# A change to a kernel

A Trainium2 kernel in raw Bass. Each change is traced through the code before it is run; then its result is given, and at the end why.

## The inputs

From the reference program:

~~~python
D_MODEL = 1024
BATCH = 1
SEQ = 4096
DEPTH = 1
DEC_BATCH = 8
DEC_SEQ = 16
PAST_LEN = 1024
CHUNK = 64
PLE_DIM = 256
H_A = 8
DK = 64
DV = 64
W_A = H_A * DV
QKV_A = 2 * H_A * DK + H_A * DV
CONV_W = 4
H_B = 8
D_B = 64
W_B = H_B * D_B
LEFT_CHUNKS = 8
BAND_PAST = LEFT_CHUNKS * CHUNK
MAX_REL = 128
N_REL = 2 * MAX_REL + 1
D_MIX = W_A + W_B
SPLIT_SIZES = (QKV_A, H_A, H_A, W_A, W_B, W_B, W_B, W_B)
D_PROJ = sum(SPLIT_SIZES)
EPS = 1e-6
kernel_name = 'hybrid_gdn_chunkband_streaming_step'
_drawn_inputs = setup_inputs
def setup_inputs(seed: int = 0) -> dict:
    key = jax.random.key(seed)
    ks = jax.random.split(key, 24)
    f32 = jnp.float32
    def nrm(k, shape, s):
        return jax.random.normal(k, shape, f32) * s
    wc = min(BAND_PAST, PAST_LEN)
    dt = jnp.exp(jax.random.uniform(ks[12], (DEPTH, H_A), f32, math.log(1e-3), math.log(1e-1)))
    return {
        'x_prompt': nrm(ks[0], (BATCH, SEQ, D_MODEL), 1.0),
        'x_sample': nrm(ks[1], (DEC_BATCH, DEC_SEQ, D_MODEL), 1.0),
        'state_conv': nrm(ks[2], (DEPTH, DEC_BATCH, CONV_W - 1, QKV_A), 1.0),
        'state_gdn': nrm(ks[3], (DEPTH, DEC_BATCH, H_A, DK, DV), 0.3),
        'cache_k': nrm(ks[4], (DEPTH, DEC_BATCH, wc, H_B, D_B), 1.0),
        'cache_v': nrm(ks[5], (DEPTH, DEC_BATCH, wc, H_B, D_B), 1.0),
        'p_prompt': nrm(ks[6], (DEPTH, BATCH, SEQ, PLE_DIM), 1.0),
        'p_sample': nrm(ks[7], (DEPTH, DEC_BATCH, DEC_SEQ, PLE_DIM), 1.0),
        'ln_g': 1.0 + nrm(ks[8], (DEPTH, D_MODEL), 0.05),
        'w_in': nrm(ks[9], (DEPTH, D_MODEL, D_PROJ), D_MODEL ** -0.5),
        'conv_w': nrm(ks[10], (DEPTH, CONV_W, QKV_A), CONV_W ** -0.5),
        'a_log': jnp.log(jax.random.uniform(ks[11], (DEPTH, H_A), f32, 1.0, 16.0)),
        'dt_bias': dt + jnp.log(-jnp.expm1(-dt)),
        'gdn_norm_g': 1.0 + nrm(ks[13], (DEPTH, DV), 0.05),
        'q_norm_g': 1.0 + nrm(ks[14], (DEPTH, D_B), 0.05),
        'k_norm_g': 1.0 + nrm(ks[15], (DEPTH, D_B), 0.05),
        'rel_bias': nrm(ks[16], (DEPTH, H_B, N_REL), 0.5),
        'w_out': nrm(ks[17], (DEPTH, D_MIX, D_MODEL), D_MIX ** -0.5),
        'w_ple_proj': nrm(ks[18], (DEPTH, PLE_DIM, D_MODEL), PLE_DIM ** -0.5),
        'ple_norm_g': 1.0 + nrm(ks[19], (DEPTH, D_MODEL), 0.05),
        'w_ple_gate': nrm(ks[20], (DEPTH, D_MODEL, D_MODEL), D_MODEL ** -0.5),
    }
def setup_inputs(seed=0):
    import zlib
    import numpy as np
    out = dict(_drawn_inputs(seed))
    spreads = {}
    factors = {'cache_k': 2.782,
     'gdn_norm_g': 3.034,
     'q_norm_g': 8.0,
     'rel_bias': 5.279,
     'ple_norm_g': 3.501}
    for name, (base, spread) in spreads.items():
        noise = np.random.default_rng([zlib.crc32(name.encode()), seed]).standard_normal(out[name].shape)
        drawn = base * np.exp(spread * noise) if base else spread * noise
        out[name] = jnp.asarray(drawn.astype(out[name].dtype))
    for name, factor in factors.items():
        out[name] = (out[name] * factor).astype(out[name].dtype)
    return out
~~~

## The kernel

This version passes the check below. Parts that the changes do not touch are left out, as marked.

~~~python
from contextlib import ExitStack
import concourse.bass as bass
import numpy as np
from concourse import mybir
F32 = mybir.dt.float32
F32R = mybir.dt.float32r
ACT = mybir.ActivationFunctionType
ALU = mybir.AluOpType
AX = mybir.AxisListType
P = 128
EPS = 1e-6
class Phase:
# ... lines 13 to 15 left out
    def sb(self, name, shape, dt=F32):
        return self.stack.enter_context(self.nc.sbuf_tensor(name, shape, dt))
    def ps(self, name, shape, dt=F32):
        return self.stack.enter_context(self.nc.psum_tensor(name, shape, dt))
    def sem(self, name):
        self.sems.append(self.nc.alloc_semaphore(name=name))
        return self.sems[-1]
# ... lines 23 to 28 left out
    for sem, value in regs:
# ... lines 30 to 43 left out
def load_weight(sp, k, stages, rows, there, lo_ok):
    if k >= len(stages):
        sp.wait_ge(lo_ok, k - len(stages) + 1)
    sp.dma_start(stages[k % len(stages)], rows).then_inc(there[k], 16)
def weight_hi(e, k, stages, hi, there, hi_ok):
    e.wait_ge(there[k], 16)
    e.activation(hi[k], stages[k % len(stages)], ACT.Copy).then_inc(hi_ok, 1)
def weight_lo(v, k, stages, hi, lo, hi_ok, lo_ok):
    v.wait_ge(hi_ok, k + 1)
    v.tensor_tensor(lo[k], stages[k % len(stages)], hi[k].bitcast(F32), ALU.subtract).then_inc(lo_ok, 1)
def slot(n):
    return n // 32 * 32 + n % 2 * 16 + n % 32 // 2
def project_a(nc, d, s):
    D, KT, QKV = s.D, s.D // P, s.QKV
    TILES = s.SEQ // P + 1
    BLOCKS = s.SEQ // (2 * P)
    G = QKV // P
    HA, N, HALO, TAPS = s.HA, 2 * P, s.CONVW - 1, s.CONVW
    C = s.DV
    PARTS, PCOLS, ROWS_S = 4, 32, 3
    MIDDLE = BLOCKS // 2
    SAMPLE = 2 * MIDDLE + 2
# ... lines 66 to 72 stand in the diff
    HALVES = len(PIECES) // 2
    with ExitStack() as stack:
# ... lines 75 to 83 stand in the diff
        raw_s = [ph.sb(f"a_raw_s{i}", [P, P]) for i in range(ROWS_S)]
        raw = [ph.sb(f"a_raw{i}", [P, HALO + N]) for i in range(RING)]
        halo = ph.sb("a_halo", [P, G, HALO])
        act = [ph.sb(f"a_act{i}", [P, G, N]) for i in range(2)]
        kq = [ph.sb(f"a_kq{i}", [P, 512]) for i in range(2)]
        qsq = ph.sb("a_qsq", [P, PAIRS, N])
        ssq_rows = ph.sb("a_ssq_rows", [P, N])
        pair_ones = ph.sb("a_pair_ones", [P, 32])
        taps = ph.sb("a_taps", [P, TAPS, G])
        w_ab = ph.sb("a_w_ab", [P, KT, PCOLS])
        lnT = ph.sb("a_lnT", [P, KT])
        ident = ph.sb("a_ident", [P, P])
        ssq = ph.sb("a_ssq", [P, 2])
        var = ph.sb("a_var", [P, 2])
        rstd = ph.sb("a_rstd", [P, 2])
# ... lines 99 to 102 left out
        gate = ph.sb("a_gate", [2 * HA, N])
        gate_s = ph.sb("a_gate_s", [2 * HA, N])
        xa, na, u, en, ln_w, sp_, gc, beta = (ph.sb(f"a_{k}", [2 * HA, N]) for k in (
# ... lines 106 to 112 stand in the diff
        ln_in = ph.sem("a_ln_in")
        w_ab_in = ph.sem("a_w_ab_in")
# ... lines 115 to 119 left out
        rated = ph.sem("a_rated")
        w_in = [ph.sem(f"a_w_in{i}") for i in range(SLOTS)]
# ... lines 122 to 133 stand in the diff
        grp_ok = ph.sem("a_grp_ok")
        evac = ph.sem("a_evac")
# ... lines 136 to 144 left out
        rows_ok = ph.sem("a_rows_ok")
        rows_out = ph.sem("a_rows_out")
# ... lines 147 to 153 stand in the diff
        V_AB, S_AB = 10 + PARTS, 3
        stage = [act[1][:, :, :].rearrange("p g n -> p (g n)")[:, i * WIDEST:(i + 1) * WIDEST] for i in range(SLOTS)]
# ... lines 156 to 166 left out
        def sets_tiles(q):
            return [SAMPLE] if sets[q] is None else [t for t in tiles_of(sets[q]) if t != SAMPLE]
# ... lines 169 to 175 left out
        product_at = {(0, 2): [0, 1], (MIDDLE, 8): [SAMPLE]}
        for b in range(1, BLOCKS):
            for x, t in enumerate(t for t in tiles_of(b) if t != SAMPLE):
# ... lines 179 to 185 left out
        def lo_part(eng, m, done):
            k, a, b = PIECES[m]
            eng.wait_ge(w_hi_ok, m + 1)
            eng.tensor_tensor(w_lo[:, k, a:b], stage[m % SLOTS][:, 0:b - a], w_hi[:, k, a:b].bitcast(F32),
                              ALU.subtract).then_inc(done, 1)
        block = stack.enter_context(nc.Block())
# ... lines 192 to 204 stand in the diff
                e = f % 2
                for c2 in range(2):
# ... lines 207 to 209 left out
            def store_rows(b):
                sp.wait_ge(rows_ok, b + 1)
                for p in range(PAIRS):
                    sp.dma_start(d.ssqT[p::PAIRS, b * N:(b + 1) * N], ssq_rows[32 * p:32 * p + 2, :])\
# ... lines 214 to 220 left out
            def store_gates(q):
                sp.wait_ge(ab_v, V_AB * (q + 1))
                b, n, ok = sets[q], N // C, ab_stored
# ... lines 224 to 227 left out
                for x, there in ((gc[0:HA, :], d.gcC), (beta[HA:2 * HA, :], d.betaC)):
                    for e in range(2):
# ... lines 230 to 238 stand in the diff
                sp.dma_start(stage[m % SLOTS][:, 0:b - a], d.w_in[k * P:(k + 1) * P, a:b]).then_inc(w_in[m % SLOTS], 16)
                if m == 12:
                    sp.dma_start(w_ab[:, :, :], d.w_in[:, QKV:QKV + PCOLS].rearrange("(k p) c -> p k c", p=P)).then_inc(w_ab_in, 16)
                if m == 5:
                    with nc.allow_non_contiguous_dma(reason="small per-channel constants, once"):
                        for j in range(TAPS):
                            sp.dma_start(taps[:, j, :], d.conv_w[j, :].rearrange("(g p) -> p g", p=P)).then_inc(consts, 16)
# ... lines 246 to 256 stand in the diff
                    for f in range(4):
                        store_kq(b - 1, f)
# ... lines 259 to 266 stand in the diff
                            store_s(g)
                    if b and x == 1:
# ... lines 269 to 278 left out
            with nc.allow_non_contiguous_dma(reason="three columns, once"):
                sp.wait_ge(halo_ok, G * BLOCKS)
                sp.dma_start(d.lastT.rearrange("(g p) t -> p g t", p=P), halo[:, :, :]).then_inc(last_rows, 16)
# ... lines 282 to 288 stand in the diff
            for i in range(ROWS_S):
                sp.wait_ge(rows_s[i], 16 * (G // ROWS_S))
        @block.gpsimd
        def _(pool):
            identity(pool, ident, filled)
# ... lines 294 to 301 left out
            def norm(t):
                a = t % 2
                pool.wait_ge(ssq_ok, t + 1)
# ... lines 305 to 310 stand in the diff
                if n >= RING:
                    pool.wait_ge(conv, TAPS * (n - RING + 1))
# ... lines 313 to 317 left out
                pool.tensor_copy(halo[:, g, :], x[:, N:]).then_inc(halo_ok, 1)
            def query_squares(b):
                x = act[b % 2][:, 0:PAIRS, :]
                pool.wait_ge(silu, G * b + PAIRS)
# ... lines 322 to 328 stand in the diff
            for b in range(BLOCKS):
                ahead = list(tiles_of(b + 1))
                for g in range(G):
                    halos(b, g)
                    if b == 0 and g < HALVES // 2:
# ... lines 334 to 361 stand in the diff
                e.activation(w_hi[:, k, a:b], stage[m % SLOTS][:, 0:b - a], ACT.Copy).then_inc(w_hi_ok, 1)
# ... lines 363 to 365 left out
            def take_kq(b, f):
# ... lines 367 to 370 left out
                e.activation(kq[f % 2][:, :], psK[:, :], ACT.Copy).then_inc(kq_ok, 1)
            def take_rows(b):
                e.wait_ge(rows_ps, b + 1)
                if b:
                    e.wait_ge(rows_out, 16 * PAIRS * b)
# ... lines 376 to 385 stand in the diff
                    split_hi(0)
# ... lines 387 to 390 left out
            def gates(kind, q):
                at, n = V_AB * q + PARTS, N if sets[q] is not None else P
                if kind == "exp":
                    e.wait_ge(ab_v, at + 2)
                    e.activation(u[:, :], na[:, :], ACT.Exp).then_inc(ab_s, 1)
                    e.activation(en[:, :], xa[:, :], ACT.Exp, scale=-1.0).then_inc(ab_s, 1)
# ... lines 397 to 399 left out
            for b in range(BLOCKS):
                ahead = list(tiles_of(b + 1))
                for g in range(G):
                    n = G * b + g
                    e.wait_ge(grp_ok, n + 1)
                    if b == MIDDLE:
                        if g >= ROWS_S:
                            e.wait_ge(rows_s[g % ROWS_S], 16 * (g // ROWS_S))
                        e.activation(raw_s[g % ROWS_S][:, :], psG[g % 4][:, N:N + P], ACT.Copy).then_inc(evac_s, 1)
                    if n >= RING:
                        e.wait_ge(conv, TAPS * (n - RING + 1))
                        e.wait_ge(halo_ok, n - RING + 1)
                    e.activation(raw[n % RING][:, HALO:], psG[g % 4][:, 0:N], ACT.Copy).then_inc(evac, 1)
# ... lines 413 to 420 left out
                        take_rows(b - 1)
# ... lines 422 to 443 stand in the diff
                        gates(*step)
# ... lines 445 to 447 left out
            take_rows(BLOCKS - 1)
# ... lines 449 to 461 stand in the diff
                        weights_ready(pe, first + k + 1)
                    last = matmul3(nc, out, w_hi[:, k, cols], w_lo[:, k, cols], xT_hi[b % 2][:, k, 0:n],
                                   xT_lo[b % 2][:, k, 0:n], k == 0, k == KT - 1)
                return last
            def gate_product(t):
                b, a = place(t)
                q = sets.index(None) if t == SAMPLE else sets.index(b)
                at = slice(0, P) if t == SAMPLE else slice(a * P, (a + 1) * P)
                pe.wait_ge(full_ok, t + 1)
# ... lines 471 to 474 left out
                if b >= 2:
# ... lines 476 to 482 stand in the diff
                a, x = f // 2, act[b % 2]
# ... lines 484 to 494 left out
            def query_sums(b):
                pe.wait_ge(qsq_ok, b + 1)
                q = sets.index(min(b + 1, BLOCKS - 1))
                pe.wait_ge(ab_v, V_AB * q + PARTS)
# ... lines 499 to 506 stand in the diff
                pe.wait_ge(lo_ok, own[-1] + 1)
                for g in range(G):
# ... lines 509 to 516 left out
                    if b and g < 4:
                        keys_queries(b - 1, g)
# ... lines 519 to 529 stand in the diff
                keys_queries(BLOCKS - 1, f)
            query_sums(BLOCKS - 1)
        @block.vector
        def _(v):
# ... lines 534 to 536 left out
            v.memset(gate_s[:, :], 1.0).then_inc(cleared, 1)
            v.wait_ge(cleared, 4)
# ... lines 539 to 557 stand in the diff
                x = raw[n % RING]
                v.wait_ge(evac, n + 1)
# ... lines 560 to 566 left out
                v.tensor_scalar(out, x[:, 0:N], taps[:, 0, g:g + 1], None, ALU.mult).then_inc(conv, 1)
                for j in range(1, TAPS):
                    v.wait_ge(conv, done + j)
                    v.scalar_tensor_tensor(out, x[:, j:j + N], taps[:, j, g:g + 1], out, ALU.mult, ALU.add).then_inc(conv, 1)
            def gates(kind, q):
                at = V_AB * q + PARTS - 1
                n, sample = (P, True) if sets[q] is None else (N, False)
                if kind == "sum":
                    v.wait_ge(ab_ok, ab_done(q))
# ... lines 576 to 578 left out
                    v.tensor_scalar(xa[:, 0:n], psAB[0:2 * HA, 0:n], dt_b[:, :], None, ALU.add).then_inc(ab_v, 1)
                    for x in range(1, PARTS):
                        v.wait_ge(ab_v, V_AB * q + x)
                        v.tensor_tensor(xa[:, 0:n], xa[:, 0:n], psAB[PCOLS * x:PCOLS * x + 2 * HA, 0:n], ALU.add).then_inc(ab_v, 1)
# ... lines 583 to 657 left out
    v, g, e, sp = [], [], [], []
# ... lines 659 to 721 left out
    when, at, left = {}, {k: 0 for k in lists}, {k: 0.0 for k in lists}
# ... lines 723 to 739 left out
def project_b(nc, d, s):
    D, KT = s.D, s.D // P
    TILES = s.SEQ // P + 1
# ... lines 743 to 746 left out
    C, HA = s.DV, s.HA
    CHUNKS = (TILES - 1) * P // C
    CC = CHUNKS // GROUPS
    LEAD, XBUFS, BANKS, STAGES, PRE, FILL, LAG = 2, 2, 5, 2, 4, 6, 3
# ... lines 751 to 777 left out
    with ExitStack() as stack:
        ph = Phase(nc, stack)
# ... lines 780 to 782 left out
        x_full = [ph.sb(f"b_x_full{i}", [P, KT, P]) for i in range(2)]
        xT_hi = [ph.sb(f"b_xT_hi{i}", [P, KT, P], F32R) for i in range(XBUFS)]
        xT_lo = [ph.sb(f"b_xT_lo{i}", [P, KT, P], F32R) for i in range(XBUFS)]
        ROWS = 3
        rows = [ph.sb(f"b_rows{i}", [P, W]) for i in range(ROWS)]
# ... lines 788 to 813 left out
        x_in = [ph.sem(f"b_x_in{i}") for i in range(XBUFS)]
        hi_ok = ph.sem("b_hi_ok")
        lo_ok = ph.sem("b_lo_ok")
# ... lines 817 to 823 left out
        gained = ph.sem("b_gained")
# ... lines 825 to 863 left out
        def recurrence(eng, counter, tmp, n, j, first, last, made, col=None):
            N, U = matrices(n)
# ... lines 866 to 868 left out
            if col is not None:
                if j == 1 or j % COPIED == 0:
                    block = slice(j // COPIED * COPIED, (j // COPIED + 1) * COPIED)
                    eng.tensor_copy(col[:, :, :], N[:, :, block].rearrange("p i j -> p j i")).then_inc(counter, 1)
# ... lines 873 to 876 left out
            for x, (c0, c1) in enumerate(parts):
# ... lines 878 to 882 left out
                eng.tensor_tensor(t, U[:, c0:c1, j:j + 1].to_broadcast([P, c1 - c0, L]),
                                  factor.unsqueeze(1).to_broadcast([P, c1 - c0, L]), ALU.mult).then_inc(counter, 1)
# ... lines 885 to 895 left out
        def _(sp):
            def load_x(n):
                if n >= 2:
                    sp.wait_ge(lo_ok, n - 1)
                sp.dma_start(x_full[n % 2][:, :, :], d.xT[visits[n][0]]).then_inc(x_in[n % 2], 16)
# ... lines 901 to 907 left out
            def store(u):
                n, seg = units[u]
                if u in gains:
                    sp.wait_ge(gained, gains.index(u) + 1)
# ... lines 912 to 918 left out
            def solve(u):
                for step in plan["sp"].get(u, ()):
# ... lines 921 to 954 left out
                    else:
                        sp.wait_ge(v_beta, n + 1)
                        sp.wait_ge(g_beta, 2 * (n + 1))
                        U = matrices(n)[1]
# ... lines 959 to 993 left out
        def _(pool):
# ... lines 995 to 999 left out
            def solve(u):
                for step in plan["g"].get(u, ()):
                    kind, n, x = (step + (0, 0))[:3]
                    N, U = matrices(n)
# ... lines 1004 to 1026 left out
                    else:
                        rows_x = slice(C // 2 + 16 * x, C // 2 + 16 * (x + 1))
                        pool.wait_ge(g_rec, rec_total(C // 2, C, n))
                        pool.tensor_tensor(U[:, rows_x, :], U[:, rows_x, :],
                                           betal[:, n, rows_x].unsqueeze(2).to_broadcast([P, 16, C]), ALU.mult).then_inc(g_beta, 1)
            for u in range(-PRE, 0):
                solve(u)
            def rstd(i):
# ... lines 1035 to 1041 left out
            def gain(u):
# ... lines 1043 to 1045 left out
                pool.tensor_tensor(out, out, norm_g[:, g:g + 1, :].to_broadcast([P, H, DB]), ALU.mult).then_inc(gained, 1)
# ... lines 1047 to 1055 left out
        def _(e):
            def weight(seg, k):
# ... lines 1058 to 1061 left out
                e.activation(w_hi[SLOT[seg]][:, k, :], there, ACT.Copy).then_inc(w_hi_ok, 1)
            def split_hi(n):
                e.wait_ge(x_in[n % 2], 16 * (n // 2 + 1))
                if n >= XBUFS:
                    e.wait_ge(prod, ends[n - XBUFS] + 1)
                e.activation(xT_hi[n % XBUFS][:, :, :], x_full[n % 2][:, :, :], ACT.Copy).then_inc(hi_ok, 1)
            def solve(u):
                for step in plan["e"].get(u, ()):
# ... lines 1070 to 1081 left out
                    else:
                        N, U = matrices(n)
# ... lines 1084 to 1089 left out
                        e.activation(U[:, part, :], N[:, :, part].rearrange("p i c -> p c i"), ACT.Copy).then_inc(s_ut, 1)
                        if x == 3:
                            e.wait_ge(filled, 2)
                            e.wait_ge(s_ut, 5 * n + 4)
                            e.activation(U[:, :, :].rearrange("p a b -> p (a b)")[:, ::C + 1], ones[:, :], ACT.Copy).then_inc(s_ut, 1)
# ... lines 1095 to 1102 left out
            for u, (n, seg) in enumerate(units):
# ... lines 1104 to 1106 left out
                if u < HEADS:
                    if u:
                        e.wait_ge(ms_ok, u)
                    e.activation(head_sq[:, :], psP[u % BANKS][:, :], ACT.Square).then_inc(sq_ok, 1)
# ... lines 1111 to 1137 left out
        def _(v):
# ... lines 1139 to 1147 left out
            def solve(u):
                for step in plan["v"].get(u, ()):
                    kind, n, x = (step + (0, 0))[:3]
                    N, U = matrices(n)
# ... lines 1152 to 1200 left out
            def scaled(i):
# ... lines 1202 to 1226 left out
M_NEG, M_NEG_S, M_EYE, M_BASE, M_LEVEL, M_OWN = 0, 1, 2, 3, 4, 10
# ... lines 1228 to 1249 left out
def delta(nc, d, s):
# ... lines 1251 to 1258 left out
    with ExitStack() as stack:
        ph = Phase(nc, stack)
        def some(name, shape, n=BUFS):
            return [ph.sb(f"d_{name}{i}", shape) for i in range(n)]
        ident = ph.sb("d_ident", [P, P])
# ... lines 1264 to 1270 left out
        rows = ph.sb("d_rows", [3 * H, s.SEQ])
# ... lines 1272 to 1290 left out
        psB = ph.ps("d_psB", [P, W])
# ... lines 1292 to 1397 left out
        def _(g):
# ... lines 1399 to 1406 left out
            def scaled(t):
# ... lines 1408 to 1632 left out
def delta_sample(nc, d, s, cache):
# ... lines 1634 to 1638 left out
    G, TAPS, HALO = s.QKV // P, s.CONVW, s.CONVW - 1
    R = NS * HALO
    BANK = 512
    RQ = 2 * TS
# ... lines 1643 to 1663 left out
    with ExitStack() as stack:
        ph = Phase(nc, stack)
        masks = ph.sb("e_masks", [P, M_OWN + 1, P])
        ident = ph.sb("e_ident", [P, P])
# ... lines 1668 to 1685 left out
        ssq, var, rn = (ph.sb(f"e_{k}", [P, 2 * H]) for k in ("ssq", "var", "rn"))
# ... lines 1687 to 1690 left out
        KT = ph.sb("e_KT", [P, PAIRS, P])
# ... lines 1692 to 1694 left out
        T, P1 = dd, base
# ... lines 1696 to 1701 left out
        ps = [ph.ps(f"e_ps{i}", [P, BANK]) for i in range(8)]
# ... lines 1703 to 1797 left out
        def _(pe):
            pe.wait_ge(raw_in, 16 * RAW)
            for_g(pe, "ident")
            def transposes(bank, src):
                for p in range(PAIRS):
                    last = nc.tensor.transpose(ps[bank][:, p * P:(p + 1) * P], src(p), ident[:, :])
                last.then_inc(t_ok, 1)
# ... lines 1805 to 1870 left out
            for h in range(H):
                for q, bank in enumerate((2, 3, 5, 6)):
                    rows = slice(q * RQ, (q + 1) * RQ)
# ... lines 1874 to 2041 left out
def attend(nc, d, s):
# ... lines 2043 to 2051 left out
    with ExitStack() as stack:
        ph = Phase(nc, stack)
        KT = ph.sb("f_KT", [P, PAIRS, s.SEQ])
# ... lines 2055 to 2070 left out
        ident = ph.sb("f_ident", [P, P])
# ... lines 2072 to 2157 left out
        def _(e):
            def probabilities(a, h):
# ... lines 2160 to 2165 left out
                e.activation(prob[h % 4][:, 0:n], neg[h % 2][:, 0:n], ACT.Exp, scale=-1.0, bias=low[a.b][:, h:h + 1],
                             accum_out=total[a.b][:, h:h + 1]).then_inc(prob_ok, 1)
# ... lines 2168 to 2208 left out
        def _(pe):
# ... lines 2210 to 2227 left out
            def scores(a, pair):
# ... lines 2229 to 2233 left out
                for at in range(0, n * P, CHUNK):
                    end = min(at + CHUNK, n * P)
                    for e in range(2):
                        rows = slice(e * C, (e + 1) * C)
# ... lines 2238 to 2368 left out
class SampleCache:
    BUFS = 3
    def __init__(self, nc, stack, s):
        W, KT = s.HB * s.DB, s.BAND // P
        def sb(name, shape):
            return stack.enter_context(nc.sbuf_tensor(name, shape, F32))
        self.rows = sb("g_rows", [P, 2 * W])
# ... lines 2376 to 2388 left out
    def load_first(self, sp, d, s):
        W, C, TS = s.HB * s.DB, s.DB, s.DECT
        fresh = slice(s.SEQ, s.SEQ + P)
        sp.dma_start(self.rows[:, :], d.rows_b[fresh, W:3 * W]).then_inc(self.rows_in, 16)
# ... lines 2393 to 2398 left out
def attend_sample(nc, d, s, cache):
# ... lines 2400 to 2403 left out
    KT, KEYS = s.BAND // P, s.BAND + TS
# ... lines 2405 to 2410 left out
    with ExitStack() as stack:
        ph = Phase(nc, stack)
        ph.sems += cache.sems
        rows, zb, k, v_ = cache.rows, cache.zb, cache.k, cache.v
# ... lines 2415 to 2429 left out
        ident, anti = ph.sb("g_ident", [P, P]), ph.sb("g_anti", [P, P])
# ... lines 2431 to 2449 left out
        def _(sp):
# ... lines 2451 to 2454 left out
            with nc.allow_non_contiguous_dma(reason="a mask of eight columns, once"):
                sp.dma_start(heads[:, :], d.masks[:, M_OWN, 0:H]).then_inc(consts, 16)
# ... lines 2457 to 2475 left out
        def _(e):
            def copies(b):
                for i in range(PAIRS // 2):
# ... lines 2479 to 2481 left out
                    e.activation(kT[b % 2][:, 2 * i, 0:s.BAND], ps_k[0][:, :], ACT.Copy).then_inc(kT_even, 1)
# ... lines 2483 to 2503 left out
        def _(pe):
# ... lines 2505 to 2536 left out
            def turn_prob(b):
# ... lines 2538 to 2543 left out
                nc.tensor.transpose(turn[0:TS, KT * P:(KT + 1) * P], prob[:, KT * P:], ident[:, :]).then_inc(turn_ps, 1)
# ... lines 2545 to 2570 left out
        def _(v):
# ... lines 2572 to 2586 left out
            v.tensor_copy(bias[:, 0:far], bias[:, far:far + 1].to_broadcast([P, far])).then_inc(start_ok, 1)
# ... lines 2588 to 2635 left out
def combine(nc, d, s):
    D, KT = s.D, s.D // P
# ... lines 2638 to 2640 left out
    TILES = s.SEQ // P + 1
# ... lines 2642 to 2646 left out
    with ExitStack() as stack:
        ph = Phase(nc, stack)
# ... lines 2649 to 2664 left out
        squares = ph.sb("h_squares", [P, D], mybir.dt.bfloat16)
        ssq, var, rstd, exponent = (ph.sb(f"h_{k}", [P, 1]) for k in ("ssq", "var", "rstd", "exponent"))
        ident = ph.sb("h_ident", [P, P])
        psT = ph.ps("h_psT", [P, D])
# ... lines 2669 to 2677 left out
        x_in = ph.sem("h_x_in")
# ... lines 2679 to 2706 left out
        def rows(prompt, sample, a):
# ... lines 2708 to 2712 left out
        def _(sp):
# ... lines 2714 to 2716 left out
            def load_x(a):
                sp.dma_start(x[:, :], rows(d.x_p, d.x_s, a)).then_inc(x_in, 16)
            def load_p(a):
                sp.dma_start(p_in_rows[a.b][:, :], rows(d.p_p, d.p_s, a)).then_inc(p_in[a.b], 16)
# ... lines 2721 to 2733 left out
            def iteration(a):
# ... lines 2735 to 2743 left out
                sp.dma_start(rows(d.y_p, d.y_s, a), y[a.b][:, :]).then_inc(stored[a.b], 16)
            pipeline(sp, iteration)
            for b in range(2):
                sp.wait_ge(stored[b], 16 * (1 + (TILES + 1 - b) // 2))
        @block.gpsimd
        def _(g):
# ... lines 2750 to 2752 left out
            def iteration(a):
                waits_apart(g, (filled, 3), [(e_sq, a.t + 1)])
                g.tensor_scalar(var[:, :], ssq[:, :], 1.0 / D, EPS, ALU.mult, ALU.add).then_inc(e_var, 1)
                g.wait_ge(e_var, a.t + 1)
                g.tensor_tensor(rstd[:, :], var[:, :], exponent[:, :], ALU.pow).then_inc(e_rstd, 1)
            pipeline(g, iteration)
        @block.scalar
        def _(sc):
            def split_weight(k):
                weight_hi(sc, k, stages, parts_hi, w_in, w_hi_ok)
            def split_m(a):
                sc.wait_ge(mT_ps, a.t + 1)
                sc.activation(mT_hi[:, :, :], psT[:, :].rearrange("p (k n) -> p k n", k=MT), ACT.Copy).then_inc(m_hi, 1)
# ... lines 2766 to 2771 left out
            def iteration(a):
                sc.wait_ge(hT_ps, a.t + 1)
                sc.activation(hT_hi[:, :, :], psT[:, :].rearrange("p (k n) -> p k n", k=KT), ACT.Copy).then_inc(h_hi, 1)
                sc.wait_ge(pT_ps, a.t + 1)
                sc.activation(pT_hi[:, :, :], psE[:, 0:s.PLE].rearrange("p (k n) -> p k n", k=PT), ACT.Copy).then_inc(p_hi, 1)
# ... lines 2777 to 2781 left out
                sc.activation(squares[:, :], psE[:, :], ACT.Square, accum_out=ssq[:, :]).then_inc(e_sq, 1)
# ... lines 2783 to 2844 left out
        def _(v):
# ... lines 2846 to 2856 left out
            def split_m(a):
                low(mT_lo, mT_hi, psT[:, :], m_hi, m_lo, a)
            def residual(a):
                v.wait_ge(x_in, 16 * (a.t + 1))
# ... lines 2861 to 2872 left out
            def iteration(a):
                low(hT_lo, hT_hi, psT[:, :], h_hi, h_lo, a)
# ... lines 2875 to 2882 left out
                for n in range(HALVES):
                    v.scalar_tensor_tensor(e[:, half(n)], psE[:, half(n)], rstd[:, :], gain[:, half(n)], ALU.mult, ALU.mult)\
# ... lines 2885 to 2894 left out
class Dram:
# ... lines 2896 to 2906 stand in the diff
    d.gdn_g, d.q_g, d.k_g, d.rel = gdn_norm_g[0], q_norm_g[0], k_norm_g[0], rel_bias[0]
    d.w_out, d.w_ple, d.ple_g, d.w_gate = w_out[0], w_ple_proj[0], ple_norm_g[0], w_ple_gate[0]
    (y_p, y_s, conv_p, gdn_p, k_p, v_p, conv_s, gdn_s, k_s, v_s) = outs
    d.y_p, d.y_s = y_p[0], y_s.rearrange("b t c -> (b t) c")
    d.conv_p, d.conv_s = conv_p[0, 0], conv_s[0].rearrange("b t c -> (b t) c")
    d.gdn_p, d.gdn_s = gdn_p[0, 0], gdn_s[0]
    d.k_p, d.v_p = k_p[0, 0].rearrange("t h c -> t (h c)"), v_p[0, 0].rearrange("t h c -> t (h c)")
    d.k_s, d.v_s = k_s[0].rearrange("b t h c -> (b t) (h c)"), v_s[0].rearrange("b t h c -> (b t) (h c)")
    def scratch(name, shape):
        return nc.dram_tensor(name, shape, F32, kind="Internal").ap()
    T = s.SEQ + P
    d.gcT = scratch("gcT", [s.HA, T])
    d.betaT = scratch("betaT", [s.HA, T])
    NCH, NT = s.SEQ // s.DV, s.SEQ // P
    d.qkvB = scratch("qkvB", [NT // 2, P, s.QKV // P, 2 * P])
    d.kq = scratch("kq", [NCH, s.HA, 2, s.DV, s.DV])
    d.UQ = scratch("UQ", [2, s.DV, NT, s.HA, 2, s.DV])
    d.gcC, d.betaC, d.ketr = (scratch(k, [NCH, s.HA, s.DV]) for k in ("gcC", "betaC", "ketr"))
    d.krow, d.qrow = (scratch(k, [NCH, s.HA, s.DV]) for k in ("krow", "qrow"))
    d.gt = scratch("gt", [NCH, s.HA])
    d.ssqT = scratch("ssqT", [s.HA, s.SEQ])
    d.lastT = scratch("lastT", [s.QKV, s.CONVW - 1])
    d.rawT_s = scratch("rawT_s", [s.QKV, P])
    d.mixed = scratch("mixed", [T, 2 * s.HB * s.DB])
    d.xT = scratch("xT", [T // P + 1, P, s.D // P, P])
    d.masks = masks
    s.EXT = 3 * P
    d.rel_ext = scratch("rel_ext", [s.HB, s.EXT])
    d.rows_b = scratch("rows_b", [T, 5 * s.HB * s.DB])
    project_a(nc, d, s)
    project_b(nc, d, s)
    delta(nc, d, s)
    with ExitStack() as stack:
        cache = SampleCache(nc, stack, s)
        delta_sample(nc, d, s, cache)
# ... lines 2942 to 2947 stand in the diff
    s.DECB, s.DECT, _ = inputs["x_sample"].shape
    _, s.CONVW, s.QKV = inputs["conv_w"].shape
    s.HA = inputs["a_log"].shape[1]
    _, s.HB, s.NREL = inputs["rel_bias"].shape
    _, _, s.BAND, _, s.DB = inputs["cache_k"].shape
    s.PLE = inputs["p_prompt"].shape[-1]
    s.DV = inputs["gdn_norm_g"].shape[1]
    return s
INPUTS = ("x_prompt", "x_sample", "state_conv", "state_gdn", "cache_k", "cache_v", "p_prompt", "p_sample", "ln_g", "w_in",
          "conv_w", "a_log", "dt_bias", "gdn_norm_g", "q_norm_g", "k_norm_g", "rel_bias", "w_out", "w_ple_proj",
          "ple_norm_g", "w_ple_gate")
def kernel(**inputs):
    import concourse.bacc as bacc
    from concourse.bass_utils import run_bass_kernel_spmd
    s = sizes(inputs)
    keep = min(s.BAND, s.SEQ)
    outputs = [(1, s.SEQ, s.D), (s.DECB, s.DECT, s.D), (1, 1, s.CONVW - 1, s.QKV), (1, 1, s.HA, s.DV, s.DV),
               (1, 1, keep, s.HB, s.DB), (1, 1, keep, s.HB, s.DB), (1, s.DECB, s.CONVW - 1, s.QKV),
               (1, s.DECB, s.HA, s.DV, s.DV), (1, s.DECB, s.DECT, s.HB, s.DB), (1, s.DECB, s.DECT, s.HB, s.DB)]
    nc = bacc.Bacc("TRN2", target_bir_lowering=False, num_devices=1)
    arrays = {f"in_{name}": np.ascontiguousarray(inputs[name]) for name in INPUTS}
# ... lines 2969 to 2974 stand in the diff
~~~

## The check

Each version is built for the chip and then run in the instruction-level simulator with its race detector on. The run must end, and the outputs must be finite and agree with the reference within bounds. A version can fail by a data race, a semaphore race, a deadlock, NaN or inf, wrong values, a read of memory that it has not written, or a refusal by the build. The simulator fills memory that was never written with NaN and refuses most reads of bytes that still belong to an earlier tile.

## Change 1, to the kernel above

~~~diff
--- before.py
+++ after.py
@@ -66,7 +66,7 @@
     order = list(range(SAMPLE)) + [TILES - 1] + list(range(SAMPLE, TILES - 1))
     sets = list(range(MIDDLE + 1)) + [None] + list(range(MIDDLE + 1, BLOCKS))
     PAIRS = HA // 2
-    RING, SLOTS = 6, 7
+    RING, SLOTS, XBUFS = 6, 7, 3
     CUTS = [0, 3 * P, 6 * P, 9 * P, QKV]
     PIECES = [(k, CUTS[i], CUTS[i + 1]) for i in range(4) for k in range(KT)]
     WIDEST = max(b - a for k, a, b in PIECES)
@@ -75,9 +75,9 @@
         ph = Phase(nc, stack)
         w_hi = ph.sb("a_w_hi", [P, KT, QKV], F32R)
         w_lo = ph.sb("a_w_lo", [P, KT, QKV], F32R)
-        x_raw = [ph.sb(f"a_x{i}", [P, D]) for i in range(2)]
+        x_raw = ph.sb("a_x", [P, D])
         squares = ph.sb("a_squares", [P, D], mybir.dt.bfloat16)
-        x_full = [ph.sb(f"a_x_full{i}", [P, KT, P]) for i in range(2)]
+        x_full = [ph.sb(f"a_x_full{i}", [P, KT, P]) for i in range(XBUFS)]
         room = [N + P if b == MIDDLE % 2 else N for b in range(2)]
         xT_hi = [ph.sb(f"a_xT_hi{i}", [P, KT, room[i]], F32R) for i in range(2)]
         xT_lo = [ph.sb(f"a_xT_lo{i}", [P, KT, room[i]], F32R) for i in range(2)]
@@ -106,7 +106,7 @@
             "xa", "na", "u", "en", "ln_w", "softplus", "gc", "beta"))
         w, c = na, u
         nx, rx, g_, bden = sp_, c, ln_w, w
-        psT = ph.ps("a_psT", [P, KT * P])
+        psB = ph.ps("a_psB", [P, 512])
         psG = [ph.ps(f"a_psG{i}", [P, 512]) for i in range(4)]
         psAB = ph.ps("a_psAB", [P, 512])
         psK = ph.ps("a_psK", [P, 512])
@@ -122,12 +122,13 @@
         w_hi_ok = ph.sem("a_w_hi_ok")
         w_lo_v = ph.sem("a_w_lo_v")
         w_lo_g = ph.sem("a_w_lo_g")
-        x_in = [ph.sem(f"a_x_in{i}") for i in range(2)]
+        x_in = ph.sem("a_x_in")
         ssq_ok = ph.sem("a_ssq_ok")
         var_ok = ph.sem("a_var_ok")
         rstd_ok = ph.sem("a_rstd_ok")
-        scaled = ph.sem("a_scaled")
-        xT_ps = ph.sem("a_xT_ps")
+        xT_in = [ph.sem(f"a_xT_in{i}") for i in range(XBUFS)]
+        gained = ph.sem("a_gained")
+        rstd_ps = ph.sem("a_rstd_ps")
         full_ok = ph.sem("a_full_ok")
         hi_ok = ph.sem("a_hi_ok")
         lo_ok = ph.sem("a_lo_ok")
@@ -147,7 +148,7 @@
         ab_ok = ph.sem("a_ab_ok")
         ab_v = ph.sem("a_ab_v")
         ab_s = ph.sem("a_ab_s")
-        spilled = [ph.sem(f"a_spilled{i}") for i in range(2)]
+        spilled = [ph.sem(f"a_spilled{i}") for i in range(XBUFS)]
         stored = [ph.sem(f"a_stored{i}") for i in range(2)]
         ab_stored = ph.sem("a_ab_stored")
         last_rows = ph.sem("a_last_rows")
@@ -192,13 +193,20 @@
         @block.sync
         def _(sp):
             def load_x(t):
-                if t >= 2:
-                    sp.wait_ge(xT_ps, t - 1)
+                if t:
+                    sp.wait_ge(ssq_ok, t)
                 src = d.x_p[order[t] * P:(order[t] + 1) * P, :] if t != SAMPLE else d.x_s
-                sp.dma_start(x_raw[t % 2][:, :], src).then_inc(x_in[t % 2], 16)
+                sp.dma_start(x_raw[:, :], src).then_inc(x_in, 16)
+            def load_xT(t):
+                if t >= XBUFS:
+                    sp.wait_ge(spilled[t % XBUFS], 16 * (t // XBUFS))
+                    sp.wait_ge(lo_ok, t - XBUFS + 1)
+                    sp.wait_ge(ab_ok, t - XBUFS + 1)
+                src = d.xT_p[order[t] * P:(order[t] + 1) * P, :] if t != SAMPLE else d.xT_s
+                sp.dma_start(x_full[t % XBUFS][:, :, :], src.rearrange("p (k n) -> p k n", k=KT)).then_inc(xT_in[t % XBUFS], 16)
             def spill(t):
                 sp.wait_ge(full_ok, t + 1)
-                sp.dma_start(d.xT[order[t]], x_full[t % 2][:, :, :]).then_inc(spilled[t % 2], 16)
+                sp.dma_start(d.xT[order[t]], x_full[t % XBUFS][:, :, :]).then_inc(spilled[t % XBUFS], 16)
             def store_kq(b, f):
                 n = 4 * b + f
                 sp.wait_ge(kq_ok, n + 1)
@@ -230,9 +238,10 @@
                         sp.dma_start(there[n * b:n * (b + 1), e * PAIRS:(e + 1) * PAIRS].rearrange("n h i -> h n i"),
                                      x[e::2, :].rearrange("h (n i) -> h n i", n=n)).then_inc(ok, 16)
             load_x(0)
+            load_xT(0)
             with nc.allow_non_contiguous_dma(reason="small per-channel constants, once"):
                 sp.dma_start(lnT[:, :], d.ln_g.rearrange("(k p) -> p k", p=P)).then_inc(ln_in, 16)
-            load_x(1)
+            load_xT(1)
             for m, (k, a, b) in enumerate(PIECES):
                 if m >= SLOTS:
                     weights_ready(sp, m - SLOTS + 1)
@@ -246,11 +255,13 @@
                         sp.wait_ge(cleared, 2)
                         sp.dma_start(dt_b[0:HA, :], d.dt_bias.rearrange("(h o) -> h o", o=1)).then_inc(consts, 16)
                         sp.dma_start(alog[0:HA, :], d.a_log.rearrange("(h o) -> h o", o=1)).then_inc(consts, 16)
+                if m == 4:
+                    load_x(1)
                 if m == 16:
                     load_x(2)
+                    load_xT(2)
                     spill(0)
                 if m == 20:
-                    load_x(3)
                     spill(1)
             for b in range(BLOCKS):
                 if b:
@@ -259,8 +270,9 @@
                         if b == MIDDLE:
                             store_s(f)
                 for x, t in enumerate(tiles_of(b + 1)):
-                    if t + 2 < TILES:
-                        load_x(t + 2)
+                    if t + 1 < TILES:
+                        load_x(t + 1)
+                        load_xT(t + 1)
                     spill(t)
                     if b == MIDDLE:
                         for g in (range(4, 8), range(8, G))[x]:
@@ -282,7 +294,8 @@
             for i in range(2):
                 sp.wait_ge(stored[i], 16 * (BLOCKS // 2))
                 sp.wait_ge(kq_out[i], 32 * 2 * BLOCKS)
-                sp.wait_ge(spilled[i], 16 * ((TILES + 1 - i) // 2))
+            for i in range(XBUFS):
+                sp.wait_ge(spilled[i], 16 * ((TILES + XBUFS - 1 - i) // XBUFS))
             sp.wait_ge(rows_out, 16 * PAIRS * BLOCKS)
             sp.wait_ge(ab_stored, stores_of(len(sets)))
             sp.wait_ge(last_rows, 16)
@@ -305,6 +318,11 @@
                 pool.tensor_scalar(var[:, a:a + 1], ssq[:, a:a + 1], 1.0 / D, EPS, ALU.mult, ALU.add).then_inc(var_ok, 1)
                 pool.wait_ge(var_ok, t + 1)
                 pool.tensor_tensor(rstd[:, a:a + 1], var[:, a:a + 1], neg_half[:, a:a + 1], ALU.pow).then_inc(rstd_ok, 1)
+            def channel_gain(t):
+                x = x_full[t % XBUFS]
+                pool.wait_ge(xT_in[t % XBUFS], 16 * (t // XBUFS + 1))
+                pool.tensor_tensor(x[:, :, :], x[:, :, :], lnT[:, :].unsqueeze(2).to_broadcast([P, KT, P]), ALU.mult)\
+                    .then_inc(gained, 1)
             def halos(b, g):
                 n = G * b + g
                 x = raw[n % RING]
@@ -322,7 +340,10 @@
                 if b:
                     pool.wait_ge(rows_ps, b)
                 pool.tensor_tensor(qsq[:, :, :], x, x, ALU.mult).then_inc(qsq_ok, 1)
+            pool.wait_ge(ln_in, 16)
+            channel_gain(0)
             norm(0)
+            channel_gain(1)
             norm(1)
             for i in range(HALVES // 2):
                 lo_part(pool, 2 * i + 1, w_lo_g)
@@ -334,28 +355,28 @@
                         lo_part(pool, HALVES + 2 * g + 1, w_lo_g)
                     if g == 0 and ahead:
                         norm(ahead[0])
+                        channel_gain(ahead[0])
                     if g == 5 and len(ahead) > 1:
                         norm(ahead[1])
+                        channel_gain(ahead[1])
                     if g == 8 and len(ahead) > 2:
                         norm(ahead[2])
+                        channel_gain(ahead[2])
                     if g == 8:
                         query_squares(b)
         @block.scalar
         def _(e):
             def square(t):
-                e.wait_ge(x_in[t % 2], 16 * (t // 2 + 1))
+                e.wait_ge(x_in, 16 * (t + 1))
                 if t:
                     e.wait_ge(ssq_ok, t)
-                e.activation(squares[:, :], x_raw[t % 2][:, :], ACT.Square, accum_out=ssq[:, t % 2:t % 2 + 1]).then_inc(ssq_ok, 1)
-            def scale(t):
-                e.wait_ge(rstd_ok, t + 1)
-                e.activation(x_raw[t % 2][:, :], x_raw[t % 2][:, :], ACT.Copy, scale=rstd[:, t % 2:t % 2 + 1]).then_inc(scaled, 1)
+                e.activation(squares[:, :], x_raw[:, :], ACT.Square, accum_out=ssq[:, t % 2:t % 2 + 1]).then_inc(ssq_ok, 1)
             def split_hi(t):
                 b, a = place(t)
                 e.wait_ge(full_ok, t + 1)
                 if b >= 2:
                     e.wait_ge(grp_ok, G * (b - 1))
-                e.activation(xT_hi[b % 2][:, :, a * P:(a + 1) * P], x_full[t % 2][:, :, :], ACT.Copy).then_inc(hi_ok, 1)
+                e.activation(xT_hi[b % 2][:, :, a * P:(a + 1) * P], x_full[t % XBUFS][:, :, :], ACT.Copy).then_inc(hi_ok, 1)
             def hi_part(m):
                 k, a, b = PIECES[m]
                 e.wait_ge(w_in[m % SLOTS], 16 * (m // SLOTS + 1))
@@ -376,10 +397,8 @@
                 e.activation(ssq_rows[:, :], psAB[:, N:], ACT.Copy).then_inc(rows_ok, 1)
             square(0)
             square(1)
-            scale(0)
             hi_part(0)
             hi_part(1)
-            scale(1)
             for m in range(2, HALVES):
                 hi_part(m)
                 if m == 4:
@@ -422,22 +441,16 @@
                     if ahead:
                         if g == 0:
                             square(ahead[0])
-                        if g == 1:
-                            scale(ahead[0])
                         if g == 4:
                             split_hi(ahead[0])
                     if len(ahead) > 1:
                         if g == 5:
                             square(ahead[1])
-                        if g == 6:
-                            scale(ahead[1])
                         if g == 9:
                             split_hi(ahead[1])
                     if len(ahead) > 2:
                         if g == 7:
                             square(ahead[2])
-                        if g == 9:
-                            scale(ahead[2])
                         if g == 11:
                             split_hi(ahead[2])
                     for step in gate_steps[b, g]:
@@ -449,13 +462,12 @@
         @block.tensor
         def _(pe):
             pe.wait_ge(filled, 7)
-            def transposes(t):
-                pe.wait_ge(scaled, t + 1)
+            def spread(t):
+                a = t % 2
+                pe.wait_ge(rstd_ok, t + 1)
                 if t:
                     pe.wait_ge(full_ok, t)
-                for k in range(KT):
-                    last = nc.tensor.transpose(psT[:, k * P:(k + 1) * P], x_raw[t % 2][:, k * P:(k + 1) * P], ident[:, :])
-                last.then_inc(xT_ps, 1)
+                nc.tensor.transpose(psB[:, 0:P], rstd[:, a:a + 1].to_broadcast([P, P]), ident[:, :]).then_inc(rstd_ps, 1)
             def product(out, cols, b, n, first):
                 for k in range(KT):
                     if first is not None:
@@ -476,7 +488,7 @@
                     pe.wait_ge(rows_ok, b if t == SAMPLE else b - 1)
                 for k0 in range(0, KT, PARTS):
                     for x in range(PARTS):
-                        last = nc.tensor.matmul(psAB[PCOLS * x:PCOLS * (x + 1), at], w_ab[:, k0 + x, :], x_full[t % 2][:, k0 + x, :],
+                        last = nc.tensor.matmul(psAB[PCOLS * x:PCOLS * (x + 1), at], w_ab[:, k0 + x, :], x_full[t % XBUFS][:, k0 + x, :],
                                                 start=k0 == 0, stop=k0 + PARTS == KT)
                 last.then_inc(ab_ok, 1)
             def keys_queries(b, f):
@@ -499,8 +511,8 @@
                 for p in range(PAIRS):
                     last = nc.tensor.matmul(psAB[32 * p:32 * (p + 1), N:], pair_ones[:, :], qsq[:, p, :], start=True, stop=True)
                 last.then_inc(rows_ps, 1)
-            transposes(0)
-            transposes(1)
+            spread(0)
+            spread(1)
             for b in range(BLOCKS):
                 own, ahead = tiles_of(b), list(tiles_of(b + 1))
                 n = P * len(own)
@@ -519,11 +531,11 @@
                     if b and g == 7:
                         query_sums(b - 1)
                     if g == 3 and ahead:
-                        transposes(ahead[0])
+                        spread(ahead[0])
                     if g == 8 and len(ahead) > 1:
-                        transposes(ahead[1])
+                        spread(ahead[1])
                     if g == 10 and len(ahead) > 2:
-                        transposes(ahead[2])
+                        spread(ahead[2])
                     for t in product_at.get((b, g), ()):
                         gate_product(t)
             for f in range(4):
@@ -539,19 +551,16 @@
             v.memset(gate[:, 0:N:C], 0.0).then_inc(cleared, 1)
             v.memset(gate_s[:, 0:N:s.DECT], 0.0).then_inc(cleared, 1)
             v.wait_ge(cleared, 6)
-            v.wait_ge(ln_in, 16)
             def full(t):
-                v.wait_ge(xT_ps, t + 1)
-                if t >= 2:
-                    v.wait_ge(spilled[t % 2], 16 * (t // 2))
-                    v.wait_ge(lo_ok, t - 1)
-                    v.wait_ge(ab_ok, t - 1)
-                v.tensor_tensor(x_full[t % 2][:, :, :], psT[:, :].rearrange("p (k n) -> p k n", k=KT),
-                                lnT[:, :].unsqueeze(2).to_broadcast([P, KT, P]), ALU.mult).then_inc(full_ok, 1)
+                x = x_full[t % XBUFS]
+                v.wait_ge(gained, t + 1)
+                v.wait_ge(rstd_ps, t + 1)
+                v.tensor_tensor(x[:, :, :], x[:, :, :], psB[:, 0:P].unsqueeze(1).to_broadcast([P, KT, P]), ALU.mult)\
+                    .then_inc(full_ok, 1)
             def split_lo(t):
                 b, a = place(t)
                 v.wait_ge(hi_ok, t + 1)
-                v.tensor_tensor(xT_lo[b % 2][:, :, a * P:(a + 1) * P], x_full[t % 2][:, :, :],
+                v.tensor_tensor(xT_lo[b % 2][:, :, a * P:(a + 1) * P], x_full[t % XBUFS][:, :, :],
                                 xT_hi[b % 2][:, :, a * P:(a + 1) * P].bitcast(F32), ALU.subtract).then_inc(lo_ok, 1)
             def convolve(b, g):
                 n = G * b + g
@@ -2896,11 +2905,12 @@
     pass
 class Sizes:
     pass
-def build(nc, args, outs, s, masks):
+def build(nc, args, outs, s, masks, columns):
     d = Dram()
     (x_prompt, x_sample, state_conv, state_gdn, cache_k, cache_v, p_prompt, p_sample, ln_g, w_in, conv_w, a_log,
      dt_bias, gdn_norm_g, q_norm_g, k_norm_g, rel_bias, w_out, w_ple_proj, ple_norm_g, w_ple_gate) = args
     d.x_p, d.x_s = x_prompt[0], x_sample.rearrange("b t c -> (b t) c")
+    d.xT_p, d.xT_s = columns["xT_p"], columns["xT_s"]
     d.ln_g, d.w_in, d.conv_w, d.a_log, d.dt_bias = ln_g[0], w_in[0], conv_w[0], a_log[0], dt_bias[0]
     d.state_conv, d.state_gdn, d.cache_k, d.cache_v = state_conv[0], state_gdn[0], cache_k[0], cache_v[0]
     d.p_p, d.p_s = p_prompt[0, 0], p_sample[0].rearrange("b t c -> (b t) c")
@@ -2942,6 +2952,15 @@
         attend_sample(nc, d, s, cache)
     attend(nc, d, s)
     combine(nc, d, s)
+def columns_first(rows):
+    T, N = rows.shape
+    tiles = np.reshape(rows, (T // P, P, N // P, P))
+    return np.ascontiguousarray(np.transpose(tiles, (0, 3, 2, 1)).reshape(T, N))
+def laid_out(inputs, s):
+    out = {}
+    out["xT_p"] = columns_first(inputs["x_prompt"][0])
+    out["xT_s"] = columns_first(np.reshape(inputs["x_sample"], (s.DECB * s.DECT, s.D)))
+    return out
 def sizes(inputs):
     s = Sizes()
     _, s.SEQ, s.D = inputs["x_prompt"].shape
@@ -2969,6 +2988,9 @@
     arrays["in_masks"] = delta_masks(s.DECT)
     args = [nc.dram_tensor(name, a.shape, F32, kind="ExternalInput").ap() for name, a in arrays.items()]
     outs = [nc.dram_tensor(f"out_{i}", shape, F32, kind="ExternalOutput").ap() for i, shape in enumerate(outputs)]
-    build(nc, args[:-1], outs, s, args[-1])
+    laid = laid_out(inputs, s)
+    columns = {name: nc.dram_tensor(f"in_{name}", a.shape, F32, kind="ExternalInput").ap() for name, a in laid.items()}
+    arrays.update({f"in_{name}": a for name, a in laid.items()})
+    build(nc, args[:len(INPUTS)], outs, s, args[-1], columns)
     r = run_bass_kernel_spmd(nc, [arrays], core_ids=[0])
     return tuple(r.results[0][f"out_{i}"] for i in range(len(outputs)))
~~~

### Trace

1. The diff in order.
   - A constant `XBUFS = 3` is added. `x_raw` goes from two `[P, D]` buffers to one, and `x_full` from two to three.
   - `psT` (1024 fp32, two banks) becomes `psB` (one bank).
   - `x_in` becomes a single semaphore and `spilled` becomes three. `xT_in` (three), `gained` and `rstd_ps` are new; `scaled` and `xT_ps` go.
   - Sync: `load_x` waits on `ssq_ok`; `load_xT` is new; the prologue and block-loop loads are rescheduled; the final `spilled` waits change.
   - Pool: `channel_gain` is new, with an early `ln_in` wait. Scalar: `scale` is removed.
   - PE: `spread` replaces `transposes`. Vector: `full` multiplies in place and loses three waits.
   - Host: `columns_first`, `laid_out`, two more inputs, and a changed `build` call.

2. Space. `x_raw` gives back 4 KiB per partition and `x_full` takes 4 KiB, so SBUF is level. PSUM was psT 2 + psG 4 + psAB 1 + psK 1 = 8 banks and becomes 7. Three more semaphores are allocated, small against the 256 on the core, of which some are reserved.

3. Layout. `columns_first` makes (tile, token, k, channel), transposes by (0, 3, 2, 1) to (tile, channel, k, token), and flattens to rows `tile*128 + p`, columns `k*128 + n`. `rearrange("p (k n) -> p k n")` therefore gives `x_full[p, k, n]` = token n, channel 128k + p. `lnT` is `"(k p) -> p k"`, the same channel index. `order[t]` picks the prompt tile, and SAMPLE takes `d.xT_s`, 128 rows.

4. `spread`: the input is `rstd[:, a:a+1]` broadcast to `[P, P]`, so in[p, j] = rstd[p]; the output is psB[j, p] = rstd[p], the token along the free axis on every partition. `full` broadcasts it over k with `unsqueeze(1)`, which is right. The operands of `full` are one SBUF and one PSUM tensor. The Trainium skill's PSUM page allows VectorE one PSUM tensor input. Pool's `channel_gain` touches SBUF only. The zero-step PE operand is an fp32 read along the free axis with 128 partitions from dim 0. The Trainium skill states no limit on a zero step there, so a builder refusal is only a small residual doubt.

5. `x_raw` reuse. `load_x(t)` waits `ssq_ok >= t`, which `square(t-1)` raises on completion; `square(t)` waits `x_in >= 16*(t+1)`. Only one load is in flight, so the shared semaphore cannot be filled by a later DMA, the danger the Trainium skill's DMA page describes.

6. `x_full` reuse. For t = 3: `spilled[0] >= 16`, `lo_ok >= 1`, `ab_ok >= 1`. These close the spill DMA, `split_lo(0)` (itself behind `split_hi(0)` by `hi_ok`), and the gate matmul. For t = 5: `spilled[2] >= 16`, `lo_ok >= 3`, `ab_ok >= 3`. The two in-place writers follow `xT_in`, then `gained` and `rstd_ps`. Readers wait `full_ok`. The last waits, `(TILES + 2 - i)//3` spills in slot i, are exact counts.

7. Did the removed `scale` order the two-slot `ssq` and `rstd`? `square(t)` rewrites `ssq[:, t%2]`, read by `norm(t-2)`. On the scalar queue, `split_hi(t-2)` comes earlier: for t = 2 it is the prologue's `split_hi(0)`; in a block, `split_hi(ahead[0])` at g=4 precedes `square(ahead[2])` at g=7. It waits `full_ok >= t-1`, hence `rstd_ps`, hence `rstd_ok` for tile t-2. So `norm(t-2)` has read `ssq` and `spread(t-2)` has read `rstd` before `square(t)` starts; `norm(t)` waits `ssq_ok >= t+1`, after that. `square(3)` also sits behind `grp_ok`, whose group waited `lo_ok >= 2`. Both slots stay ordered.

8. `psB` reuse: `spread(t)` waits `full_ok >= t`, so `full(t-1)` has read it. No other engine uses that bank.

9. Prologue progress. Scalar's `square(1)` needs `load_x(1)`, now issued at m=4, before any weight slot wait (m=7 is the first); it waits only `ssq_ok >= 1`. Pool's `channel_gain(0)`, `norm(0)`, `channel_gain(1)`, `norm(1)` need loads 0 and 1 and `ln_in`, all issued early. PE's `spread(1)` needs `full_ok >= 1`. `spill(0)` at m=16 follows from these. Nothing in it needs a later piece.

10. Block 0. `load_x(3)` moved from m=20 to after all 32 pieces. Could scalar's `square(3)` at g=5 hold up the pieces? Piece 31 waits `weights_ready(sp, 25)`, that is pieces 0 to 24. Pool's odd share is piece 17 + 2g, so 23 falls at g=3. The scalar and vector lines for 24 are left out; the matching pace of two pieces a group puts 24 at g=4, before `square(3)`. `load_xT(3)` needs `ab_ok >= 1` from `product_at[(0, 2)]`, reached before Pool's g=5.

11. Middle blocks. `load_x(ahead[1])` is now issued in the same block, after `store_kq(b-1, 0..3)`. Scalar must reach `take_kq(b-1, 3)` before its `square(ahead[1])` at g=5. PE makes those products at g=0 to 3, and the scalar placement is in left-out lines above the squares. A call at any g up to 5 suffices; a later one would hang. This is the main unseen point.

12. Do `load_xT`'s waits close a cycle? `load_xT(t+1)` needs the gate product of tile t-2. The old `full(t)` waited `ab_ok >= t-1`, the same product, and `spill(t)`, next on sync, waited for that `full`. So sync stalls on nothing it did not already need there. At MIDDLE-1 the third tile asks for `ab_ok >= 2*MIDDLE+1`; the old `full(2*MIDDLE+2)` asked for that as well, before PE's `lo_ok` wait opening block MIDDLE. At MIDDLE, `load_xT(2*MIDDLE+5)` needs the SAMPLE product at g=8, while `store_s(4..7)` has already been issued, so scalar can pass g=7.

13. Pool may stall in `channel_gain(ahead[1])` at g=5. `norm(ahead[1])` precedes it, so `spread` at g=8 proceeds; halos through g=5 let scalar evacuate to g=11 as far as the ring goes. Tile t-2's product needs neither.

14. Host call: `args[:len(INPUTS)]` gives 21 inputs and `args[-1]` is still the masks; the new names are added to `arrays` before the run.

15. No fault is found in the printed lines. The riskiest new access is `load_xT` overwriting an `x_full` slot; its three waits on `spilled`, `lo_ok` and `ab_ok` close it. The remaining risk is a hang from the later `load_x` against unseen scalar positions, then a refused operand. The forecast is a pass.

Verdict before the run: it passes the check (chance of passing: 82 in 100).

### Result

The version passed the check.

## Why change 1 passed

A near version deadlocked:

~~~text
DeadlockException: Deadlock detected!
simulate(): machine quiescent with 11 timeline(s) still parked — deadlock:
  Core 0: SP waits for an instruction of its own.
  The program has branches, so an instruction said to be still to come may never run.
  Core 0: SP is stuck at I-105 (EventSemaphore, just before kernel.py:206): a_spilled0 (Sem149) is 0 and must be >= 16. SP I-108 (DMACopy, kernel.py:209) would add 16, but comes 2 instructions after this wait, on the same engine; 16 more instructions would add to it.
[cut]
~~~

From that version to this one (the hunks that bear on the fault; 8 others are left out):

~~~diff
--- before.py
+++ after.py
@@ -67,5 +67,5 @@
     sets = list(range(MIDDLE + 1)) + [None] + list(range(MIDDLE + 1, BLOCKS))
     PAIRS = HA // 2
-    RING, SLOTS, XBUFS = 6, 7, 2
+    RING, SLOTS, XBUFS = 6, 7, 3
     CUTS = [0, 3 * P, 6 * P, 9 * P, QKV]
     PIECES = [(k, CUTS[i], CUTS[i + 1]) for i in range(4) for k in range(KT)]
~~~

The place most easily broken is the sync engine's own order at `if m == 16:`. There `load_xT(2)` is issued just ahead of `spill(0)`. Inside `load_xT`, the waits stand under `if t >= XBUFS:`. With `XBUFS = 3`, 2 is below 3, so the load goes into the unused slot 2 and waits for nothing.

With the near version's `XBUFS = 2`, `load_xT(2)` targets slot 0 and first waits `spilled[0] >= 16`. The only first increment of that semaphore comes from `spill(0)`, later on the same queue. The message says this: SP is stuck at I-105, `a_spilled0` "is 0 and must be >= 16", and I-108, which would add 16, "comes 2 instructions after this wait, on the same engine". It does not name the load, but in the printed code a wait for 16 on `spilled[0]` with `XBUFS = 2` belongs to `load_xT(2)` alone.

The rule, from the code and the message, is that an in-order queue cannot pass a wait that only its own later instruction satisfies. In the block loop `load_xT(t + 1)` needs the spill of tile t-2, which sync has already issued. The first guarded load, `load_xT(3)`, comes after `spill(0)`.

Eight other hunks differ too and are not printed; the message reports only the wait on `a_spilled0`. No chip run is shown.

The trace in hindsight. The forecast was right. Step 6 (slot reuse from t = 3) and step 12 (no cycle from `load_xT`'s waits) carried it, but neither tested sync's order of `load_xT(2)` before `spill(0)`; step 9 passed that place with "`spill(0)` at m=16 follows from these". The near version failed there. Recounted: load 5 needs `lo_ok` and `ab_ok` at 3, piece 31 needs 25 pieces, and Pool's piece 23 falls at g=3.

Steps 10 and 11 rested on left-out lines (piece 24 at g=4, the place of `take_kq`). The simulated pass settles those hang doubts for this build, and step 4's doubt about the zero-step transpose operand as far as build and simulator go.

To carry over. When a buffer's reload and the store that frees it sit on one queue, list that queue's order for the first load that meets the reuse wait, and check that the freeing store is issued before it. Repeat this for the changed buffer count, prologue included.
